# A change to a kernel

A Trainium2 kernel in Tile. Each change is traced through the code before it is run; then its result is given, and at the end why.

## The inputs

From the reference program:

~~~python
D_MODEL = 2048
BATCH = 1
SEQ = 256
DEPTH = 1
RWKV_HEAD_DIM = 64
RWKV_HEADS = (D_MODEL // 2) // RWKV_HEAD_DIM
RWKV_DIM = RWKV_HEADS * RWKV_HEAD_DIM
DECAY_LORA = 64
ICLR_LORA = 64
GATE_LORA = 160
ATTN_HEAD_DIM = 64
ATTN_Q_HEADS = (D_MODEL // 2) // ATTN_HEAD_DIM
ATTN_KV_HEADS = max(1, ATTN_Q_HEADS // 8)
ATTN_GROUP = ATTN_Q_HEADS // ATTN_KV_HEADS
WINDOW = 128
FFN_DIM = 4 * D_MODEL
NORM_EPS = 1e-6
RWKV_GN_EPS = 64e-5
N_BRANCHES = 2
RWKV_COLS = 3 * RWKV_DIM + DECAY_LORA + ICLR_LORA + GATE_LORA
ATTN_Q_COLS = ATTN_Q_HEADS * ATTN_HEAD_DIM
ATTN_KV_COLS = ATTN_KV_HEADS * ATTN_HEAD_DIM
ATTN_COLS = ATTN_Q_COLS + 2 * ATTN_KV_COLS
GATE_COLS = N_BRANCHES * D_MODEL
IN_COLS = RWKV_COLS + ATTN_COLS + GATE_COLS
kernel_name = "hybrid_rwkv7_swa_sink_alibi_block"
_first_inputs = setup_inputs
~~~

The reference program's inputs, by name, type and shape:

~~~text
x: float32 [1, 256, 2048]
c: float32 [1, 2048]
w_ada: float32 [1, 2048, 12288]
b_ada: float32 [1, 12288]
norm1_gain: float32 [1, 2048]
w_in: float32 [1, 2048, 8736]
b_in: float32 [1, 8736]
rwkv_mix: float32 [1, 3360]
rwkv_w0: float32 [1, 1024]
rwkv_w2: float32 [1, 64, 1024]
rwkv_a0: float32 [1, 1024]
rwkv_a2: float32 [1, 64, 1024]
rwkv_g2: float32 [1, 160, 1024]
rwkv_k_k: float32 [1, 1024]
rwkv_k_a: float32 [1, 1024]
rwkv_r_k: float32 [1, 16, 64]
rwkv_ln_w: float32 [1, 1024]
rwkv_ln_b: float32 [1, 1024]
attn_sinks: float32 [1, 16]
w_branch_rwkv: float32 [1, 1024, 2048]
w_branch_attn: float32 [1, 1024, 2048]
w_out: float32 [1, 2048, 2048]
norm2_gain: float32 [1, 2048]
w_up: float32 [1, 2048, 8192]
w_down: float32 [1, 8192, 2048]
final_gain: float32 [2048]
~~~

## The kernel

This version passes the check below. Parts that the changes do not touch are left out, as marked.

~~~python
import math
from contextlib import ExitStack
import numpy as np
import concourse.bass as bass
import concourse.tile as tile
from concourse import mybir
from concourse._compat import with_exitstack
F32 = mybir.dt.float32
F32R = mybir.dt.float32r
AF = mybir.ActivationFunctionType
ALU = mybir.AluOpType
AX = mybir.AxisListType
PSUM = bass.MemoryType.PSUM
P = 128
T = 256
D = 2048
KC = D // P
C = 1024
FFN = 4 * D
HQ = 16
WIN = 128
L = 64
RAWB = 3
NMM = 4
NSUM = 2
NG1 = 2
RATE_BG2 = 0.5
RATE_BG = 0.7
RATE_ADA = 1.0
RATE_ATT = 1.0
RATE_RW = 1.3
WAIT16 = 3
CSPLIT = 0
ASPLIT = 0
SEQ_ATT = 0
PE_SEGS = ()
NCH = T // L
NORM_EPS = 1e-6
GN_EPS = 64e-5
KAPPA = -math.exp(-0.5)
O_R, O_K, O_V, O_WD, O_GD = 0, 1024, 2048, 3072, 3200
O_Q, O_AK, O_GR, O_GA = 3360, 4384, 4640, 6688
K_ID, K_BO, K_MT, K_B2, K_LV, K_DI, K_RS, K_ON, K_I16 = 0, 128, 256, 384, 386, 450, 834, 1094, 1222
K_N = 1478
def _constants():
    k = np.zeros((P, K_N), np.float32)
    p = np.arange(P)
    k[:, K_ID:K_ID + P] = np.eye(P)
    k[:, K_BO:K_BO + P] = (p[:, None] // L) == (p[None, :] // L)
    s = (p % L)[:, None]
    t = np.arange(L)[None, :]
    k[:, K_MT:K_MT + L] = t > s
    k[:, K_MT + L:K_MT + 2 * L] = t >= s
    k[:, K_B2:K_B2 + 2] = (p[:, None] // L) == np.arange(2)[None, :]
    tt_, ss_ = s, t
    k[:, K_LV:K_LV + L] = (tt_ // 32 == ss_ // 32) & ((tt_ // 16) % 2 == 1) & ((ss_ // 16) % 2 == 0)
    k[:, K_I16:K_I16 + 256] = np.eye(16).reshape(1, -1)
    q = p[:, None]
    j = np.arange(P)[None, :]
    far = np.float32(1e30)
    own = np.where(q >= j, q - j, far)
    k[:, K_DI:K_DI + P] = own
    k[:, K_DI + 2 * P:K_DI + 3 * P] = own
    dp = q + WIN - j
    k[:, K_DI + P:K_DI + 2 * P] = np.where((dp >= 0) & (dp < WIN), dp, far)
    rs = np.ones((NCH, L + 1), np.float32)
    rs[:, 0] = 0
    k[:, K_RS:K_RS + NCH * (L + 1)] = rs.reshape(1, -1)
    k[:, K_ON:K_ON + P] = 1.0
    return k
@with_exitstack
def hybrid_block(ctx: ExitStack, tc, x, c, w_ada, b_ada, norm1_gain, w_in, b_in, rwkv_mix, rwkv_w0,
# ... lines 73 to 76 left out
    V, S, G, TE = nc.vector, nc.scalar, nc.gpsimd, nc.tensor
    const = ctx.enter_context(tc.tile_pool(name="const", bufs=1))
    wp = ctx.enter_context(tc.tile_pool(name="wp", bufs=2))
    hp = ctx.enter_context(tc.tile_pool(name="hp", bufs=1))
    mm = ctx.enter_context(tc.tile_pool(name="mm", bufs=NMM, space=PSUM))
    ax = ctx.enter_context(tc.tile_pool(name="ax", bufs=8 - NMM, space=PSUM))
    uid = [0]
    def nm(s):
        uid[0] += 1
        return f"{s}_{uid[0]}"
    def ps_mm():
        return mm.tile([P, 512], F32, tag="mm", name=nm("mm"))
    def ps_ax():
        return ax.tile([P, 512], F32, tag="ax", name=nm("ax"))
    kt = const.tile([P, K_N], F32, name="kt")
    nc.sync.dma_start(kt[:, 0:P], consts[:, 0:P])
    ident = kt[:, K_ID:K_ID + P]
    bones = kt[:, K_BO:K_BO + P]
    ones = kt[:, K_ON:K_ON + P]
    colA = const.tile([P, P], F32, name="colA")
    colB = const.tile([P, 72], F32, name="colB")
    colC = const.tile([P, 96], F32, name="colC")
    cpad = const.tile([P, KC, 32], F32, name="cpad")
    omm = const.tile([P, 27], F32, name="omm")
    bom = const.tile([P, 27], F32, name="bom")
    sc1 = const.tile([P, KC], F32, name="sc1")
    sh1 = const.tile([P, KC], F32, name="sh1")
    sc2 = const.tile([P, KC], F32, name="sc2")
    sh2 = const.tile([P, KC], F32, name="sh2")
    gtc = const.tile([P, 2 * KC], F32, name="gtc")
    kam = const.tile([P, 8], F32, name="kam")
    sinkb = const.tile([P, HQ], F32, name="sinkb")
    A_BR, A_BL, A_BQ, A_BK, A_BG, A_MX, A_ML, A_G1, A_C = 0, 24, 27, 35, 37, 69, 93, 96, 112
    B_W0, B_A0, B_KK, B_KA, B_RK, B_LW, B_LB, B_G2 = 0, 8, 16, 24, 32, 40, 48, 56
    mx_ctx = ExitStack()
    mx = mx_ctx.enter_context(tc.tile_pool(name="mx", bufs=1, reuse_waits="tile"))
    def tl(tag, shape=(T,), bufs=1, dt=F32):
        return mx.tile([P] + list(shape), dt, tag=tag, bufs=bufs, name=nm(tag))
    def ada_tile(seg, part, q):
        t = wp.tile([P, 4, 512], F32, tag="raw", bufs=RAWB, name=nm("ada"))
        nc.sync.dma_start(t[:], w_ada[q * 512:(q + 1) * 512, seg * D + part * 512:seg * D + (part + 1) * 512]
                          .rearrange("(a p) n -> p a n", p=P))
        return t
    rowA = tl("vt", (P,), 2)
    rowB = tl("bt", (P,), 2)
    rowC = tl("kt", (P,), 2)
    rowc = tl("vt", (P,), 2)
    G.memset(rowA[:], 0.0)
    G.memset(cpad[:], 0.0)
    def rows(dst, r0, src, n):
        S.dma_start(dst[r0:r0 + n, :], src.rearrange("(a b) -> a b", b=P))
    nc.sync.dma_start(rowc[0:16, :], c.rearrange("(a b) -> a b", b=P))
    ahead = [ada_tile(1, 0, q) for q in range(RAWB)]
    xt = [tl("tt", (D,), 2) for _ in range(2)]
    for tb in range(2):
        nc.sync.dma_start(xt[tb][:], x[tb * P:(tb + 1) * P, :])
    nc.sync.dma_start(kt[:, P:], consts[:, P:])
    rows(rowA, A_G1, norm1_gain, 16)
    rows(rowC, 0, b_ada, 96)
    rows(rowA, A_BR, b_in[0:3328], 26)
    S.dma_start(rowA[26:27, 0:32], b_in[3328:3360].rearrange("(a b) -> a b", a=1))
    rows(rowA, A_BQ, b_in[O_Q:O_Q + 42 * P], 42)
    rows(rowA, A_MX, rwkv_mix[0:3328], 26)
    S.dma_start(rowA[95:96, 0:32], rwkv_mix[3328:3360].rearrange("(a b) -> a b", a=1))
    for r0, src, n in ((B_W0, rwkv_w0, 8), (B_A0, rwkv_a0, 8), (B_KK, rwkv_k_k, 8),
                       (B_KA, rwkv_k_a, 8), (B_RK, rwkv_r_k, 8), (B_LW, rwkv_ln_w, 8),
                       (B_LB, rwkv_ln_b, 8), (B_G2, norm2_gain, 16)):
        rows(rowB, r0, src, n)
    S.dma_start(sinkb[:], attn_sinks.rearrange("(a b) -> a b", a=1).broadcast_to([P, HQ]))
    pc = ps_ax()
    TE.transpose(pc[:, 0:KC], rowc[0:KC, :], kt[0:KC, K_ID:K_ID + KC])
    S.activation(cpad[:, :, 0], pc[:, 0:KC], AF.Sigmoid)
    V.tensor_tensor(cpad[:, :, 0], cpad[:, :, 0], pc[:, 0:KC], op=ALU.mult)
    for row, colt, n in ((rowA, colA, P), (rowC, colC, 96), (rowB, colB, 72)):
        pa = ps_ax()
        TE.transpose(pa[:, 0:n], row[0:n, :], kt[0:n, K_ID:K_ID + n])
        V.tensor_copy(colt[:], pa[:, 0:n])
    V.tensor_scalar(kam[:], colB[:, B_KA:B_KA + 8], -1.0, 1.0, op0=ALU.mult, op1=ALU.add)
    V.tensor_scalar(omm[:], colA[:, A_MX:A_MX + 27], -1.0, 1.0, op0=ALU.mult, op1=ALU.add)
    V.tensor_tensor(bom[:], omm[:], colA[:, 0:27], op=ALU.mult)
    def ada_sum(acc, n, dst, c0, seg, gain):
        ps = ps_ax()
        for j in range(n):
            TE.matmul(ps[:, j:j + 1], lhsT=acc[:, j * P:(j + 1) * P], rhs=ones[:, 0:1], start=True, stop=True)
        o = dst[:, c0:c0 + n]
        V.tensor_tensor(o, ps[:, 0:n], colC[:, seg * KC + c0:seg * KC + c0 + n], op=ALU.add)
        if gain is not None:
            V.scalar_tensor_tensor(o, in0=o, scalar=1.0, in1=gain[:, c0:c0 + n], op0=ALU.add, op1=ALU.mult)
    def ada_pe(seg, part, dst, gain):
        pg = ps_ax()
        for q in range(4):
            t = ahead.pop(0) if ahead else ada_tile(seg, part, q)
            for a in range(4):
                TE.matmul(pg[32 * a:32 * a + 32, :], lhsT=cpad[:, 4 * q + a, :], rhs=t[:, a, :],
                          start=(q == 0), stop=(q == 3))
            yield
        acc = wp.tile([P, 512], F32, tag="acc", bufs=2, name=nm("acc"))
        S.copy(acc[:], pg[:])
        ada_sum(acc, 4, dst, 4 * part, seg, gain)
    def ada_dve(seg, part, dst, gain):
        acc = wp.tile([P, 512], F32, tag="acc", bufs=2, name=nm("acc"))
# ... lines 178 to 187 left out
        ada_sum(acc, 4, dst, 4 * part, seg, gain)
    def ada_vec(seg, dst, gain=None):
        for part in range(4):
            yield from (ada_pe if seg in PE_SEGS else ada_dve)(seg, part, dst, gain)
    def drain(g):
        for _ in g:
            pass
    def rows_of(dst, wide, cols):
        V.tensor_copy(wide[:], cols.unsqueeze(2).broadcast_to([P, KC, P]))
        for j in range(4):
            ps = ps_ax()
            for i in range(4):
                TE.matmul(ps[:, i * P:(i + 1) * P], lhsT=wide[:, 4 * j + i, :], rhs=ident, start=True, stop=True)
            S.copy(dst[:, j * 512:(j + 1) * 512], ps[:])
# ... lines 202 to 204 left out
    def advance(queue):
        while queue:
            try:
                next(queue[0])
                return
            except StopIteration:
                queue.pop(0)
    def pulse():
        for n, queue in (("bg", bg), ("att", att), ("rw", rw)):
            owed[n] += rate[n]
            while owed[n] >= 1.0:
                owed[n] -= 1.0
                advance(queue)
    def finish(queue):
        while queue:
            advance(queue)
    def split(raw, n, width):
        step = max(1, 1024 // width)
        for a in range(0, n, step):
            m = min(step, n - a)
            hi = wp.tile([P, m, width], F32R, tag="whi", bufs=4, name=nm("whi"))
            lo = wp.tile([P, m, width], F32R, tag="wlo", bufs=4, name=nm("wlo"))
            S.copy(hi[:], raw[:, a:a + m, :])
            V.tensor_tensor(lo[:], raw[:, a:a + m, :], hi[:].bitcast(F32), op=ALU.subtract)
            yield a, m, hi, lo
    def feed(w, k0, nk, cols, blocks, xh, xl, begin, end):
        width = sum(m for _, _, m in blocks)
        raw = wp.tile([P, nk, width], F32, tag="raw", bufs=RAWB, name=nm("raw"))
# ... lines 233 to 247 left out
    def cols_product(w, kblocks, c0, widths, xh, xl):
        ps = ps_mm()
        for k0 in range(0, kblocks, 8):
            feed(w, k0, 8, [(c0, sum(widths))], [(ps, j, m) for j, m in enumerate(widths)], xh, xl, 0, kblocks - 1)
        return ps
    def rows_product(w, kb0, kblocks, c0, uh, ul):
        pss = [ps_mm(), ps_ax()]
        wv = w.rearrange("(kc p) n -> p kc n", p=P)
        for k0 in range(0, kblocks, 4):
            raw = wp.tile([P, 4, 512], F32, tag="raw", bufs=RAWB, name=nm("raw"))
            nc.sync.dma_start(raw[:], wv[:, kb0 + k0:kb0 + k0 + 4, c0:c0 + 512])
            for a, n, hi, lo in split(raw, 4, 512):
                for kk in range(n):
                    k = k0 + a + kk
                    for tb in range(2):
                        sl = slice(tb * P, (tb + 1) * P)
                        for i, (uu, wt) in enumerate(((uh, hi), (uh, lo), (ul, hi))):
                            TE.matmul(pss[tb][:], lhsT=uu(k)[:, sl], rhs=wt[:, kk, :],
                                      start=(k == 0 and i == 0), stop=(k == kblocks - 1 and i == 2))
            pulse()
        return pss
    st_s = tl("m", (20,), 4)
    sq = hp.tile([P, 8, T], F32, tag="hA0", name="sq")[:].rearrange("p a b -> p (a b)")
    xn_ = [tl("ar", (4, T), 2) for _ in range(2)] + [tl(n, (2, T), 2) for n in ("vt", "bt") for _ in range(2)]
    def xnT(k, n=1):
        t, o = (xn_[k // 4], k % 4) if k < 8 else (xn_[2 + (k - 8) // 2], k % 2)
        return t[:, o:o + n, :].rearrange("p a b -> p (a b)")
    def rstd_of(dst, ss, n, eps):
        V.tensor_scalar(dst, ss, 1.0 / n, eps, op0=ALU.mult, op1=ALU.add)
        S.activation(dst, dst, AF.Sqrt)
        V.reciprocal(dst, dst)
    for tb in range(2):
        S.activation(sq, xt[tb][:], AF.Square, accum_out=st_s[:, tb:tb + 1])
    rstd_of(st_s[:, 2:4], st_s[:, 0:2], D, NORM_EPS)
    S.activation(xt[0][:], xt[0][:], AF.Copy, scale=st_s[:, 2:3])
    V.tensor_scalar(xt[1][:], xt[1][:], st_s[:, 3:4], None, op0=ALU.mult)
    for k2 in range(KC // 2):
        ps = ps_ax()
        for i in range(2):
            for tb in range(2):
                k = 2 * k2 + i
                TE.transpose(ps[:, i * T + tb * P:i * T + (tb + 1) * P], xt[tb][:, k * P:(k + 1) * P], ident)
        S.copy(xnT(2 * k2, 2), ps[:])
    def halves(what):
        ts = [[hp.tile([P, 8, T], F32R, tag=f"{n}{i}", name=nm(what)) for i in range(2)] for n in ("hA", "hB")]
        return [(lambda k, t=t: t[k // 8][:, k % 8, :]) for t in ts]
    hA, hB = halves("h")
    def flat(t, g=0):
        return t[:, 2 * g:2 * g + 2, :].rearrange("p a b -> p (a b)")
    def modulated(part):
        gemv = ada_pe if part == 0 else ada_dve
        yield from gemv(1, part, sc1, colA[:, A_G1:A_G1 + KC])
        yield from gemv(0, part, sh1, None)
        for k in range(4 * part, 4 * part + 4):
            t = xnT(k)
            V.tensor_scalar(t, t, sc1[:, k:k + 1], sh1[:, k:k + 1], op0=ALU.mult, op1=ALU.add)
            S.copy(hA(k), t)
            V.tensor_tensor(hB(k), t, hA(k).bitcast(F32), op=ALU.subtract)
    e_l, e_k, e_r, e_v, e_kv, e_q = [ps_mm() for _ in range(NMM)] + [ps_ax() for _ in range(6 - NMM)]
    kept = ((e_l, O_WD, e_kv, O_AK), (e_k, O_K, e_r, O_R), (e_v, O_V, e_q, O_Q))
    q8 = const.tile([P, 8], F32, name="q8")
    V.tensor_scalar(q8[:], colA[:, A_BQ:A_BQ + 8], 0.125, None, op0=ALU.mult)
    grd = tc.dram_tile([16, P, 2 * T], F32, name="grd")
    qd = tc.dram_tile([4, P, 2 * T], F32, name="qd")
    rkvd = tc.dram_tile([6, P, 2 * T], F32, name="rkvd")
# ... lines 313 to 317 left out
    rest = [(t_s1, 0), (t_s1, 1), (t_s2, 0), (t_s2, 1)] + rest
    def shifted(dst, ps, m, j):
        mix, om = colA[0:m, A_MX + j:A_MX + j + 1], omm[0:m, j:j + 1]
        S.activation(dst[:, 1:T], ps[:, 1:T], AF.Identity, bias=colA[0:m, j:j + 1], scale=om)
        S.activation(dst[:, 0:1], ps[:, 0:1], AF.Identity, bias=bom[0:m, j:j + 1], scale=om)
        V.scalar_tensor_tensor(dst[:, 1:T], in0=ps[:, 0:T - 1], scalar=mix, in1=dst[:, 1:T],
                               op0=ALU.mult, op1=ALU.add)
    tw = mx.tile([P, T], F32, name="tw")
    sgd = mx.tile([P, T], F32, name="sgd")
    sgd2 = mx.tile([32, T], F32, name="sgd2")
    HS = [slice(0, L), slice(L, 2 * L)]
    sbd = [[[mx.tile([P, P], F32, name=nm("sbd")) for _ in range(2)] for i in range(2)] for j in range(2)]
    for j in range(2):
        for i in range(2):
            for t in sbd[j][i]:
                G.memset(t[:], 0.0)
    def c4(t):
        return t.rearrange("p (c t) -> p c t", c=NCH)
    def chunk(c):
        return slice(c * L, (c + 1) * L)
    def zipped(gens):
        gens = list(gens)
        while gens:
            for g in list(gens):
                try:
                    next(g)
                except StopIteration:
                    gens.remove(g)
            yield
    yrd = tc.dram_tile([4, P, T], F32, name="yrd")
    yr, spilled = {}, set()
    A_RKV = (("k", 8), ("r", 0), ("v", 16))
    def prep(ss, st, scr):
# ... lines 351 to 355 left out
        for i in range(2):
            b = 2 * ss + i
            kT, rT, vT = [st["in"][:, n, i, :] for n in range(3)]
            p4 = tl("p4", (4 * T + NCH,), 2)
            aT, eN, kk = [p4[:, o * T:(o + 1) * T] for o in range(3)]
            eP = p4[:, 3 * T:].rearrange("p (c t) -> p c t", c=NCH)
            def col(o):
                return colB[:, o + b:o + b + 1]
            lw = tl("lw", (P,), 2)
            cl = slice(b * P, (b + 1) * P)
            nc.sync.dma_start(lw[0:L, :], rwkv_w2[:, cl])
            nc.sync.dma_start(lw[L:P, :], rwkv_a2[:, cl])
            p1 = ps_ax()
            TE.matmul(p1[:, 0:T], lhsT=lw[0:L, :], rhs=tw[0:L, :], start=True, stop=True)
            p2 = ps_ax()
            TE.matmul(p2[:, 0:T], lhsT=lw[L:P, :], rhs=tw[L:P, :], start=True, stop=True)
            G.memset(eP[:, :, 0:1], 0.0)
            S.activation(eP[:, :, 1:], c4(p1[:, 0:T]), AF.Sigmoid, bias=col(B_W0), scale=1.0)
            S.activation(aT, p2[:, 0:T], AF.Sigmoid, bias=col(B_A0), scale=1.0)
            yield
            S.activation(kk, kT, AF.Square, scale=col(B_KK))
            pn = ps_ax()
            for tb in range(2):
                TE.matmul(pn[:, 2 * tb:2 * tb + 2], lhsT=kk[:, tb * P:(tb + 1) * P], rhs=kt[:, K_B2:K_B2 + 2],
                          start=True, stop=True)
            rn = tl("rn", (4,), 2)
            V.tensor_scalar(rn[:], pn[:, 0:4], 1e-24, None, op0=ALU.max)
            S.activation(rn[:], rn[:], AF.Sqrt)
            V.reciprocal(rn[:], rn[:])
            rx = tl("yn", (4, L), 2)
            S.copy(rx[:], rn[:].unsqueeze(2).broadcast_to([P, 4, L]))
            cs = tl("cs", (NCH, L + 1), 2)
            V.tensor_tensor_scan(cs[:].rearrange("p c t -> p (c t)"), data0=kt[:, K_RS:K_RS + NCH * (L + 1)],
                                 data1=p4[:, 3 * T:], initial=0.0,
                                 op0=ALU.mult, op1=ALU.add)
            gi = g4[:, i, :]
            V.tensor_copy(gi[:, 0:NCH], cs[:, :, 32])
            V.tensor_tensor(cs[:], cs[:], gi[:, 0:NCH].unsqueeze(2).broadcast_to([P, NCH, L + 1]), op=ALU.subtract)
            S.activation(eP, cs[:], AF.Exp, scale=KAPPA)
            S.activation(c4(eN), cs[:, :, 1:], AF.Exp, scale=-KAPPA)
            V.tensor_tensor(gi[:, 4:7], cs[:, 0:3, L], gi[:, 1:4], op=ALU.add)
            S.activation(gi[:, 4:7], gi[:, 4:7], AF.Exp, scale=KAPPA)
            yield
            pn = ps_ax()
            for tb in range(2):
                TE.matmul(pn[:, tb * P:(tb + 1) * P],
                          lhsT=rx[:, 2 * tb:2 * tb + 2, :].rearrange("p a b -> p (a b)"), rhs=ident,
                          start=True, stop=True)
            V.scalar_tensor_tensor(kk, in0=kT, scalar=col(B_KK), in1=pn[:, 0:T], op0=ALU.mult, op1=ALU.mult)
            km = tl("km", (T,), 2)
            S.activation(km[:], aT, AF.Identity, bias=kam[:, b:b + 1], scale=col(B_KA))
            V.tensor_tensor(km[:], km[:], kT, op=ALU.mult)
            V.tensor_tensor(ar[:, i, :, 0, :], c4(kk), eP[:, :, 0:L], op=ALU.mult)
            bn = tl("cs", (T,), 2)
            V.scalar_tensor_tensor(bn[:], in0=kk, scalar=-1.0, in1=aT, op0=ALU.mult, op1=ALU.mult)
            V.tensor_tensor(bn[:], bn[:], eN, op=ALU.mult)
            ke = eN
            V.tensor_tensor(ke, km[:], eN, op=ALU.mult)
            V.tensor_tensor(ar[:, i, :, 1, :], c4(rT), eP[:, :, 1:], op=ALU.mult)
            V.scalar_tensor_tensor(km[:], in0=rT, scalar=col(B_RK), in1=km[:], op0=ALU.mult, op1=ALU.mult)
            yield
            while "sums" not in spilled:
                print("wait sums")
                yield
            if i == 0:
                st["tt"] = tt = tl("tt", (8, 2, P), 2)
            mt = kt[:, K_MT:K_MT + P].rearrange("p (o n) -> p o n", o=1).broadcast_to([P, NCH, P])
            for h in range(2):
                pT = ps_ax()
                for c in range(NCH):
                    cp, p = c // 2, c % 2
                    a2 = ar[HS[h], i, c].rearrange("p a b -> p (a b)")
# ... lines 428 to 477 left out
        for _ in range(WAIT16):
            yield
    U8 = range(8)
    def levels(st, dd):
        tt = st["tt"]
        W = dd[:, 8:12].rearrange("p a x n -> p (a x) n")
# ... lines 484 to 491 left out
        for x_ in range(2):
# ... lines 493 to 516 left out
    def chain(j, st, dd):
# ... lines 518 to 520 left out
        for c in range(NCH):
            cp, p = c // 2, c % 2
            R = HS[p]
# ... lines 524 to 545 left out
            for i in range(2):
# ... lines 547 to 572 left out
                if c:
                    TE.matmul(pR[R, 320:320 + P], lhsT=ar[:, i, c, 1, :], rhs=Sm[:], start=False,
                              stop=True, skip_group_check=True)
                S.copy(y[R, i, cp, :], pR[R, 320:320 + P])
            yield
    def norm(ss, st):
        y = st["y"][:].rearrange("p i c n -> p i (c n)")
        for i in range(2):
            b = 2 * ss + i
            bs = tl("bs", (NCH, 6), 2)
            mv = tl("mv", (NCH, 2), 2)
            for c in range(NCH):
                V.bn_stats(bs[:, c, :], y[:, i, chunk(c)])
                V.bn_aggr(mv[:, c, :], bs[:, c, :])
            rd = tl("rd", (NCH,), 2)
            V.tensor_scalar(rd[:], mv[:, :, 1], GN_EPS, None, op0=ALU.add)
            S.activation(rd[:], rd[:], AF.Sqrt)
            V.reciprocal(rd[:], rd[:])
            for c in range(NCH):
                V.tensor_scalar(y[:, i, chunk(c)], y[:, i, chunk(c)], mv[:, c, 0:1], rd[:, c:c + 1],
                                op0=ALU.subtract, op1=ALU.mult)
            lg = tl("lg", (2, P), 2)
            cl = slice(b * P, (b + 1) * P)
            nc.sync.dma_start(lg[:, 0, :], rwkv_g2[0:P, cl])
            nc.sync.dma_start(lg[0:32, 1, :], rwkv_g2[P:P + 32, cl])
            yield
            pF = ps_ax()
            for cp in range(2):
                TE.transpose(pF[:, cp * P:(cp + 1) * P], y[:, i, cp * P:(cp + 1) * P], ident)
            TE.matmul(pF[:, T:], lhsT=lg[:, 0, :], rhs=sgd[:], start=True, stop=False)
            TE.matmul(pF[:, T:], lhsT=lg[0:32, 1, :], rhs=sgd2[:], start=False, stop=True)
            yo = tl("yn", (T,), 2)
            S.activation(yo[:], pF[:, 0:T], AF.Identity, bias=colB[:, B_LB + b:B_LB + b + 1],
# ... lines 606 to 613 left out
    def split_y(b, yo):
        S.copy(yr["hi"][:, b, :], yo)
        V.tensor_tensor(yr["lo"][:, b, :], yo, yr["hi"][:, b, :].bitcast(F32), op=ALU.subtract)
    def rwkv(in0, in1):
        inp, last = [in0, in1], []
        for ss in (0, 2):
# ... lines 620 to 644 left out
    kd = mx.tile([P, 2, T], F32, name="kd")
    vtok = mx.tile([P, 2, P], F32, name="vtok")
    yad = tc.dram_tile([8, P, T], F32, name="yad")
    def attention(qb, qT):
# ... lines 649 to 663 left out
        def m2(i):
            return m[:, 4 * i:4 * i + 4].rearrange("p (o h) -> p o h", o=2)
        V.tensor_tensor(m2(0), m2(0), sk, op=ALU.max)
        V.tensor_scalar(m[:, 4:8], m[:, 0:4], -1.0, None, op0=ALU.mult)
        V.tensor_tensor(m2(2), sk, m2(0), op=ALU.subtract)
# ... lines 669 to 703 left out
        yield
    def pair(q2, qT=None):
        if qT is None:
            qT = tl("qa", (2, T), 2)
            nc.sync.dma_start(flat(qT), qd[q2])
        two = [attention(2 * q2 + i, qT[:, i]) for i in range(2)]
        if SEQ_ATT:
            for g in two:
                yield from g
        else:
            yield from zipped(two)
    def begin_heads():
        shifted(tw, e_l[:, 0:T], P, 24)
        S.activation(tw[0:L, :], tw[0:L, :], AF.Tanh)
        shifted(sgd, e_l[:, T:2 * T], P, 25)
        S.activation(sgd[:], sgd[:], AF.Sigmoid)
        in0, in1 = [tl("in", (3, 2, T), 2) for _ in range(2)]
        for n, ((_, a_b), e) in enumerate(zip(A_RKV, (e_k, e_r, e_v))):
            for i in range(2):
                shifted(in0[:, n, i, :], e[:, i * T:(i + 1) * T], P, a_b + i)
        for n, (_, a_b) in enumerate(A_RKV):
# ... lines 725 to 728 left out
    def begin_attention():
        kvf = tl("sT", (2, T), 2)
        for i in range(2):
            S.activation(kvf[:, i, :], e_kv[:, i * T:(i + 1) * T], AF.Identity,
                         bias=colA[:, A_BK + i:A_BK + i + 1], scale=1.0)
        q0 = tl("qa", (2, T), 2)
        for i in range(2):
            S.activation(q0[:, i, :], e_q[:, i * T:(i + 1) * T], AF.Identity, bias=q8[:, i:i + 1], scale=0.125)
        for kv in range(2):
            for hh in range(2):
                G.tensor_copy(kd[HS[hh], kv, :], kvf[HS[kv], 0, :])
        ps = ps_ax()
        for kb in range(2):
            TE.transpose(ps[:, kb * P:(kb + 1) * P], kvf[:, 1, kb * P:(kb + 1) * P], ident)
        S.copy(vtok[:].rearrange("p a b -> p (a b)"), ps[:, 0:2 * P])
        for q2 in range(4):
            att.append(pair(q2, q0 if q2 == 0 else None))
    drain(modulated(0))
    def gate_out(g, t, src):
        for i in range(2):
            bc = A_BG + 2 * g + i
            S.activation(t[:, i, :], src[:, i * T:(i + 1) * T], AF.Sigmoid, bias=colA[:, bc:bc + 1], scale=1.0)
        nc.sync.dma_start(grd[g], flat(t))
    for part in range(4):
        k0 = 4 * part
        if part < 3:
            bg.append(modulated(part + 1))
            rate["bg"] = RATE_ADA
        for p0, c0, p1, c1 in kept:
            feed(w_in, k0, 4, [(c0, 256), (c1, 256)], [(p, j, P) for p in (p0, p1) for j in range(2)],
                 hA, hB, 0, KC - 1)
        for g2 in range(0, len(sums), 2):
            two = sums[g2:g2 + 2]
            ps = [ps_ax() for _ in two]
            feed(w_in, k0, 4, [(c, 256) for _, c in two], [(p, j, P) for p in ps for j in range(2)],
                 hA, hB, k0, k0 + 3)
# ... lines 765 to 790 left out
    def gates(g):
        ps = cols_product(w_in, KC, O_GR + g * 256, [P, P], hA, hB)
        gate_out(g, tl("gr", (2, T), 3), ps)
    def keyed(ss):
        for n, (_, a_b) in enumerate(A_RKV):
            ps = cols_product(w_in, KC, (O_K, O_R, O_V)[n] + ss * 256, [P, P], hA, hB)
            t = tl("gr", (2, T), 3)
            for i in range(2):
                shifted(t[:, i, :], ps[:, i * T:(i + 1) * T], P, a_b + 2 * ss + i)
            nc.sync.dma_start(rkvd[3 * (ss - 2) + n], flat(t))
            spilled.add((ss, n))
    spilled.add("sums")
    rate["bg"] = RATE_BG
    left = list(range(NSUM, 16))
# ... lines 805 to 807 left out
    keyed(3)
    ps = cols_product(w_in, KC, O_WD + 256, [32], hA, hB)
    shifted(sgd2, ps[0:32, 0:T], 32, 26)
    S.activation(sgd2[:], sgd2[:], AF.Sigmoid)
    for g in left[NG1:]:
        gates(g)
    print("att left", len(att))
    finish(att)
    yh, yl = halves("ya")
    for q2 in range(4):
        t = tl("qa", (2, T), 2)
        nc.sync.dma_start(t[:], yad[2 * q2:2 * q2 + 2].rearrange("b p t -> p b t"))
        for i in range(2):
            S.copy(yh(2 * q2 + i), t[:, i, :])
            V.tensor_tensor(yl(2 * q2 + i), t[:, i, :], yh(2 * q2 + i).bitcast(F32), op=ALU.subtract)
    for g in range(8):
        t = tl("gr", (2, T), 3)
        nc.sync.dma_start(flat(t), grd[8 + g])
        ps = cols_product(w_branch_attn, 8, g * 256, [P, P], yh, yl)
        V.tensor_tensor(flat(t), ps[:], flat(t), op=ALU.mult)
        nc.sync.dma_start(mad[g], flat(t))
    rate["bg"] = RATE_BG2
    print("rw left", len(rw))
# ... lines 831 to 833 left out
    for g in range(8):
        t = tl("gr", (2, T), 3)
        nc.sync.dma_start(flat(t), grd[g])
        ma = tl("sT", (2, T), 2)
        nc.sync.dma_start(flat(ma), mad[g])
        ps = cols_product(w_branch_rwkv, 8, g * 256, [P, P], yh, yl)
        o = flat(t)
        V.tensor_tensor(o, ps[:], o, op=ALU.mult)
        V.tensor_tensor(o, o, flat(ma), op=ALU.add)
        for i in range(2):
            k = 2 * g + i
            S.copy(mhi(k), t[:, i, :])
            V.tensor_tensor(mlo(k), t[:, i, :], mhi(k).bitcast(F32), op=ALU.subtract)
    mx_ctx.close()
    ml = ctx.enter_context(tc.tile_pool(name="ml", bufs=1, reuse_waits="tile"))
    x1 = ml.tile([P, 2, D], F32, name="x1")
    for tb in range(2):
        nc.sync.dma_start(x1[:, tb, :], x[tb * P:(tb + 1) * P, :])
    acc = ml.tile([P, 2, D], F32, name="accd")
    x1T = ml.tile([P, KC, T], F32, tag="ug", bufs=2, name="x1T")
    wide = ml.tile([P, KC, P], F32, tag="fg", name="wide1")
    gt1 = ml.tile([P, D], F32, tag="gt", name="gt1")
    rows_of(gt1, wide, gtc[:, 0:KC])
    ss2 = ml.tile([P, 16], F32, name="ss2")
    for cg in range(4):
        pss = rows_product(w_out, 0, KC, cg * 512, mhi, mlo)
        print('bg left', len(bg)) if cg == 3 else None
        cs_ = slice(cg * 512, (cg + 1) * 512)
        for tb in range(2):
            t = ml.tile([P, 512], F32, tag="tt", bufs=2, name=nm("tt"))
            V.tensor_tensor(t[:], pss[tb][:], gt1[:, cs_], op=ALU.mult)
            V.tensor_tensor(x1[:, tb, cs_], x1[:, tb, cs_], t[:], op=ALU.add)
            S.activation(t[:], x1[:, tb, cs_], AF.Square, accum_out=ss2[:, tb * 4 + cg:tb * 4 + cg + 1])
        for k2 in range(2):
            ps = ps_ax()
            for i in range(2):
                k = cg * 4 + k2 * 2 + i
                for tb in range(2):
                    TE.transpose(ps[:, i * T + tb * P:i * T + (tb + 1) * P], x1[:, tb, k * P:(k + 1) * P], ident)
            k = cg * 4 + k2 * 2
            S.copy(x1T[:, k:k + 2, :].rearrange("p a b -> p (a b)"), ps[:])
    finish(bg)
    V.tensor_reduce(ss2[:, 8:10], ss2[:, 0:8].rearrange("p (a b) -> p a b", a=2), axis=AX.X, op=ALU.add)
    rstd_of(ss2[:, 10:12], ss2[:, 8:10], D, NORM_EPS)
    rb = ml.tile([P, 2, P], F32, name="rb")
    S.copy(rb[:], ss2[:, 10:12].unsqueeze(2).broadcast_to([P, 2, P]))
    ps = ps_ax()
    for tb in range(2):
        TE.matmul(ps[:, tb * P:(tb + 1) * P], lhsT=rb[:, tb, :], rhs=ident, start=True, stop=True)
    rbc = ml.tile([P, T], F32, name="rbc")
    S.copy(rbc[:], ps[:, 0:T])
    hA, hB = halves("h2")
    for k in range(KC):
        V.scalar_tensor_tensor(x1T[:, k, :], in0=x1T[:, k, :], scalar=sc2[:, k:k + 1], in1=rbc[:],
                               op0=ALU.mult, op1=ALU.mult)
        S.activation(hA(k), x1T[:, k, :], AF.Identity, bias=sh2[:, k:k + 1], scale=1.0)
        V.scalar_tensor_tensor(hB(k), in0=x1T[:, k, :], scalar=sh2[:, k:k + 1],
                               in1=hA(k).bitcast(F32), op0=ALU.add, op1=ALU.subtract)
    bg.append(ada_vec(5, gtc[:, KC:]))
    rate['bg'] = 0.4
    NG = 8
    def up(g):
        u = ml.tile([P, 2, 8, T], F32R, tag="ug", bufs=2, name=nm("u"))
        for c2 in range(4):
            ps = cols_product(w_up, KC, g * 1024 + c2 * 256, [P, P], hA, hB)
            t = ml.tile([P, 512], F32, tag="tt", bufs=2, name=nm("tt"))
            uh = u[:, 0, 2 * c2:2 * c2 + 2, :].rearrange("p a b -> p (a b)")
            ul = u[:, 1, 2 * c2:2 * c2 + 2, :].rearrange("p a b -> p (a b)")
            S.activation(t[:], ps[:], AF.Relu)
            V.tensor_tensor(t[:], t[:], t[:], op=ALU.mult)
            S.copy(uh, t[:])
            V.tensor_tensor(ul, t[:], uh.bitcast(F32), op=ALU.subtract)
        return u
    def down(g, u):
        for cg in range(4):
            cs_ = slice(cg * 512, (cg + 1) * 512)
            pss = rows_product(w_down, g * 8, 8, cg * 512, *[(lambda k, a=a: u[:, a, k, :]) for a in range(2)])
            for tb in range(2):
                if g == 0:
                    S.copy(acc[:, tb, cs_], pss[tb][:])
                else:
                    V.tensor_tensor(acc[:, tb, cs_], acc[:, tb, cs_], pss[tb][:], op=ALU.add)
                if g == NG - 1:
                    o = acc[:, tb, cs_]
                    V.tensor_tensor(o, o, gt2[:, cs_], op=ALU.mult)
                    V.tensor_tensor(o, o, x1[:, tb, cs_], op=ALU.add)
                    t = ml.tile([P, 512], F32, tag="tt", bufs=2, name=nm("tt"))
                    S.activation(t[:], o, AF.Square, accum_out=ss2[:, tb * 4 + cg:tb * 4 + cg + 1])
                    V.tensor_tensor(o, o, fg[:, cs_], op=ALU.mult)
    prev = up(0)
    for g in range(NG):
        nxt = up(g + 1) if g + 1 < NG else None
        if g == NG - 2:
            finish(bg)
            wide = ml.tile([P, KC, P], F32, tag="fg", name="wide2")
            gt2 = ml.tile([P, D], F32, tag="gt", name="gt2")
            rows_of(gt2, wide, gtc[:, KC:])
            fg = ml.tile([P, D], F32, tag="fg", name="fg")
            nc.sync.dma_start(fg[:], final_gain.rearrange("(a b) -> a b", a=1).broadcast_to([P, D]))
        down(g, prev)
        prev = nxt
    V.tensor_reduce(ss2[:, 8:10], ss2[:, 0:8].rearrange("p (a b) -> p a b", a=2), axis=AX.X, op=ALU.add)
    rstd_of(ss2[:, 12:14], ss2[:, 8:10], D, NORM_EPS)
    for tb in range(2):
        for hf in range(2):
            cs_ = slice(hf * 1024, (hf + 1) * 1024)
            if hf:
                S.activation(acc[:, tb, cs_], acc[:, tb, cs_], AF.Copy, scale=ss2[:, 12 + tb:13 + tb])
            else:
                V.tensor_scalar(acc[:, tb, cs_], acc[:, tb, cs_], ss2[:, 12 + tb:13 + tb], None, op0=ALU.mult)
            nc.sync.dma_start(out[tb * P:(tb + 1) * P, cs_], acc[:, tb, cs_])
_INS = ['x', 'c', 'w_ada', 'b_ada', 'norm1_gain', 'w_in', 'b_in', 'rwkv_mix', 'rwkv_w0', 'rwkv_w2',
        'rwkv_a0', 'rwkv_a2', 'rwkv_g2', 'rwkv_k_k', 'rwkv_k_a', 'rwkv_r_k', 'rwkv_ln_w', 'rwkv_ln_b',
        'attn_sinks', 'w_branch_rwkv', 'w_branch_attn', 'w_out', 'norm2_gain', 'w_up', 'w_down',
        'final_gain']
def kernel(**inputs):
# ... lines 950 to 953 left out
    for name in _INS:
# ... lines 955 to 961 left out
        args.append(nc.dram_tensor(f"in_{name}_dram", a.shape, mybir.dt.from_np(a.dtype), kind="ExternalInput").ap())
    k = _constants()
    arrays["consts_dram"] = k
    args.append(nc.dram_tensor("consts_dram", k.shape, F32, kind="ExternalInput").ap())
    args.append(nc.dram_tensor("out_0_dram", (T, D), F32, kind="ExternalOutput").ap())
# ... lines 967 to 971 left out
~~~

## The check

Each version is built for the chip and then run in the instruction-level simulator with its race detector on. The run must end, and the outputs must be finite and agree with the reference within bounds. A version can fail by a data race, a semaphore race, a deadlock, NaN or inf, wrong values, a read of memory that it has not written, or a refusal by the build. The simulator fills memory that was never written with NaN and refuses most reads of bytes that still belong to an earlier tile. Tile gives a tile its slot at its first write; tiles of one tag take their slots in the order in which the code first writes them, while other ready work may be reordered; a deadlock over slots is found when the kernel is built.

## Change 1, to the kernel above

~~~diff
--- before.py
+++ after.py
@@ -7,6 +7,7 @@
 from concourse._compat import with_exitstack
 F32 = mybir.dt.float32
 F32R = mybir.dt.float32r
+I32 = mybir.dt.int32
 AF = mybir.ActivationFunctionType
 ALU = mybir.AluOpType
 AX = mybir.AxisListType
@@ -28,6 +29,7 @@
 RATE_BG = 0.7
 RATE_ADA = 1.0
 RATE_ATT = 1.0
+NFIRST = 7
 RATE_RW = 1.3
 WAIT16 = 3
 CSPLIT = 0
@@ -40,7 +42,7 @@
 KAPPA = -math.exp(-0.5)
 O_R, O_K, O_V, O_WD, O_GD = 0, 1024, 2048, 3072, 3200
 O_Q, O_AK, O_GR, O_GA = 3360, 4384, 4640, 6688
-K_ID, K_BO, K_MT, K_B2, K_LV, K_DI, K_RS, K_ON, K_I16 = 0, 128, 256, 384, 386, 450, 834, 1094, 1222
+K_ID, K_ON, K_BO, K_MT, K_B2, K_LV, K_DI, K_RS, K_I16 = 0, 128, 256, 384, 512, 514, 578, 962, 1222
 K_N = 1478
 def _constants():
     k = np.zeros((P, K_N), np.float32)
@@ -89,13 +91,13 @@
     def ps_ax():
         return ax.tile([P, 512], F32, tag="ax", name=nm("ax"))
     kt = const.tile([P, K_N], F32, name="kt")
-    nc.sync.dma_start(kt[:, 0:P], consts[:, 0:P])
+    nc.sync.dma_start(kt[:, 0:2 * P], consts[:, 0:2 * P])
     ident = kt[:, K_ID:K_ID + P]
     bones = kt[:, K_BO:K_BO + P]
     ones = kt[:, K_ON:K_ON + P]
     colA = const.tile([P, P], F32, name="colA")
     colB = const.tile([P, 72], F32, name="colB")
-    colC = const.tile([P, 96], F32, name="colC")
+    colC = const.tile([P, 112], F32, name="colC")
     cpad = const.tile([P, KC, 32], F32, name="cpad")
     omm = const.tile([P, 27], F32, name="omm")
     bom = const.tile([P, 27], F32, name="bom")
@@ -124,36 +126,29 @@
     G.memset(rowA[:], 0.0)
     G.memset(cpad[:], 0.0)
     def rows(dst, r0, src, n):
-        S.dma_start(dst[r0:r0 + n, :], src.rearrange("(a b) -> a b", b=P))
+        G.dma_start(dst[r0:r0 + n, :], src.rearrange("(a b) -> a b", b=P))
     nc.sync.dma_start(rowc[0:16, :], c.rearrange("(a b) -> a b", b=P))
     ahead = [ada_tile(1, 0, q) for q in range(RAWB)]
     xt = [tl("tt", (D,), 2) for _ in range(2)]
     for tb in range(2):
         nc.sync.dma_start(xt[tb][:], x[tb * P:(tb + 1) * P, :])
-    nc.sync.dma_start(kt[:, P:], consts[:, P:])
-    rows(rowA, A_G1, norm1_gain, 16)
     rows(rowC, 0, b_ada, 96)
+    rows(rowC, 96, norm1_gain, 16)
     rows(rowA, A_BR, b_in[0:3328], 26)
-    S.dma_start(rowA[26:27, 0:32], b_in[3328:3360].rearrange("(a b) -> a b", a=1))
+    G.dma_start(rowA[26:27, 0:32], b_in[3328:3360].rearrange("(a b) -> a b", a=1))
     rows(rowA, A_BQ, b_in[O_Q:O_Q + 42 * P], 42)
     rows(rowA, A_MX, rwkv_mix[0:3328], 26)
-    S.dma_start(rowA[95:96, 0:32], rwkv_mix[3328:3360].rearrange("(a b) -> a b", a=1))
+    G.dma_start(rowA[95:96, 0:32], rwkv_mix[3328:3360].rearrange("(a b) -> a b", a=1))
     for r0, src, n in ((B_W0, rwkv_w0, 8), (B_A0, rwkv_a0, 8), (B_KK, rwkv_k_k, 8),
                        (B_KA, rwkv_k_a, 8), (B_RK, rwkv_r_k, 8), (B_LW, rwkv_ln_w, 8),
                        (B_LB, rwkv_ln_b, 8), (B_G2, norm2_gain, 16)):
         rows(rowB, r0, src, n)
-    S.dma_start(sinkb[:], attn_sinks.rearrange("(a b) -> a b", a=1).broadcast_to([P, HQ]))
+    G.dma_start(sinkb[:], attn_sinks.rearrange("(a b) -> a b", a=1).broadcast_to([P, HQ]))
     pc = ps_ax()
     TE.transpose(pc[:, 0:KC], rowc[0:KC, :], kt[0:KC, K_ID:K_ID + KC])
-    S.activation(cpad[:, :, 0], pc[:, 0:KC], AF.Sigmoid)
+    S.activation(cpad[:, :, 0], pc[:, 0:KC], AF.Tanh, scale=0.5)
+    V.tensor_scalar(cpad[:, :, 0], cpad[:, :, 0], 1.0, 0.5, op0=ALU.add, op1=ALU.mult)
     V.tensor_tensor(cpad[:, :, 0], cpad[:, :, 0], pc[:, 0:KC], op=ALU.mult)
-    for row, colt, n in ((rowA, colA, P), (rowC, colC, 96), (rowB, colB, 72)):
-        pa = ps_ax()
-        TE.transpose(pa[:, 0:n], row[0:n, :], kt[0:n, K_ID:K_ID + n])
-        V.tensor_copy(colt[:], pa[:, 0:n])
-    V.tensor_scalar(kam[:], colB[:, B_KA:B_KA + 8], -1.0, 1.0, op0=ALU.mult, op1=ALU.add)
-    V.tensor_scalar(omm[:], colA[:, A_MX:A_MX + 27], -1.0, 1.0, op0=ALU.mult, op1=ALU.add)
-    V.tensor_tensor(bom[:], omm[:], colA[:, 0:27], op=ALU.mult)
     def ada_sum(acc, n, dst, c0, seg, gain):
         ps = ps_ax()
         for j in range(n):
@@ -272,13 +267,34 @@
     def xnT(k, n=1):
         t, o = (xn_[k // 4], k % 4) if k < 8 else (xn_[2 + (k - 8) // 2], k % 2)
         return t[:, o:o + n, :].rearrange("p a b -> p (a b)")
-    def rstd_of(dst, ss, n, eps):
-        V.tensor_scalar(dst, ss, 1.0 / n, eps, op0=ALU.mult, op1=ALU.add)
-        S.activation(dst, dst, AF.Sqrt)
-        V.reciprocal(dst, dst)
+    def rsqrt(y, x_, t, steps=3):
+        V.tensor_scalar(t.bitcast(I32), x_.bitcast(I32), 1, None, op0=ALU.arith_shift_right)
+        V.tensor_scalar(y.bitcast(I32), t.bitcast(I32), -1, 0x5f3759df, op0=ALU.mult, op1=ALU.add)
+        for _ in range(steps):
+            V.tensor_tensor(t, y, y, op=ALU.mult)
+            V.scalar_tensor_tensor(t, in0=t, scalar=-0.5, in1=x_, op0=ALU.mult, op1=ALU.mult)
+            V.scalar_tensor_tensor(y, in0=t, scalar=1.5, in1=y, op0=ALU.add, op1=ALU.mult)
+    def rstd_of(dst, ss, n, eps, t):
+        V.tensor_scalar(ss, ss, 1.0 / n, eps, op0=ALU.mult, op1=ALU.add)
+        rsqrt(dst, ss, t)
+    def modulated(part):
+        gemv = ada_pe if part == 0 else ada_dve
+        yield from gemv(1, part, sc1, colC[:, 96:96 + KC])
+        yield from gemv(0, part, sh1, None)
+        for k in range(4 * part, 4 * part + 4):
+            t = xnT(k)
+            V.tensor_scalar(t, t, sc1[:, k:k + 1], sh1[:, k:k + 1], op0=ALU.mult, op1=ALU.add)
+            S.copy(hA(k), t)
+            V.tensor_tensor(hB(k), t, hA(k).bitcast(F32), op=ALU.subtract)
+    first = modulated(0)
+    for _ in range(NFIRST):
+        next(first)
+    pa = ps_ax()
+    TE.transpose(pa[:, 0:112], rowC[0:112, :], kt[0:112, K_ID:K_ID + 112])
+    V.tensor_copy(colC[:], pa[:, 0:112])
     for tb in range(2):
         S.activation(sq, xt[tb][:], AF.Square, accum_out=st_s[:, tb:tb + 1])
-    rstd_of(st_s[:, 2:4], st_s[:, 0:2], D, NORM_EPS)
+    rstd_of(st_s[:, 2:4], st_s[:, 0:2], D, NORM_EPS, st_s[:, 4:6])
     S.activation(xt[0][:], xt[0][:], AF.Copy, scale=st_s[:, 2:3])
     V.tensor_scalar(xt[1][:], xt[1][:], st_s[:, 3:4], None, op0=ALU.mult)
     for k2 in range(KC // 2):
@@ -294,19 +310,9 @@
     hA, hB = halves("h")
     def flat(t, g=0):
         return t[:, 2 * g:2 * g + 2, :].rearrange("p a b -> p (a b)")
-    def modulated(part):
-        gemv = ada_pe if part == 0 else ada_dve
-        yield from gemv(1, part, sc1, colA[:, A_G1:A_G1 + KC])
-        yield from gemv(0, part, sh1, None)
-        for k in range(4 * part, 4 * part + 4):
-            t = xnT(k)
-            V.tensor_scalar(t, t, sc1[:, k:k + 1], sh1[:, k:k + 1], op0=ALU.mult, op1=ALU.add)
-            S.copy(hA(k), t)
-            V.tensor_tensor(hB(k), t, hA(k).bitcast(F32), op=ALU.subtract)
     e_l, e_k, e_r, e_v, e_kv, e_q = [ps_mm() for _ in range(NMM)] + [ps_ax() for _ in range(6 - NMM)]
     kept = ((e_l, O_WD, e_kv, O_AK), (e_k, O_K, e_r, O_R), (e_v, O_V, e_q, O_Q))
     q8 = const.tile([P, 8], F32, name="q8")
-    V.tensor_scalar(q8[:], colA[:, A_BQ:A_BQ + 8], 0.125, None, op0=ALU.mult)
     grd = tc.dram_tile([16, P, 2 * T], F32, name="grd")
     qd = tc.dram_tile([4, P, 2 * T], F32, name="qd")
     rkvd = tc.dram_tile([6, P, 2 * T], F32, name="rkvd")
@@ -370,20 +376,20 @@
             p2 = ps_ax()
             TE.matmul(p2[:, 0:T], lhsT=lw[L:P, :], rhs=tw[L:P, :], start=True, stop=True)
             G.memset(eP[:, :, 0:1], 0.0)
-            S.activation(eP[:, :, 1:], c4(p1[:, 0:T]), AF.Sigmoid, bias=col(B_W0), scale=1.0)
-            S.activation(aT, p2[:, 0:T], AF.Sigmoid, bias=col(B_A0), scale=1.0)
+            S.activation(eP[:, :, 1:], c4(p1[:, 0:T]), AF.Tanh, bias=col(B_W0), scale=0.5)
+            V.tensor_scalar(eP[:, :, 1:], eP[:, :, 1:], 1.0, 0.5, op0=ALU.add, op1=ALU.mult)
+            S.activation(aT, p2[:, 0:T], AF.Tanh, bias=col(B_A0), scale=0.5)
             yield
             S.activation(kk, kT, AF.Square, scale=col(B_KK))
             pn = ps_ax()
             for tb in range(2):
                 TE.matmul(pn[:, 2 * tb:2 * tb + 2], lhsT=kk[:, tb * P:(tb + 1) * P], rhs=kt[:, K_B2:K_B2 + 2],
                           start=True, stop=True)
-            rn = tl("rn", (4,), 2)
-            V.tensor_scalar(rn[:], pn[:, 0:4], 1e-24, None, op0=ALU.max)
-            S.activation(rn[:], rn[:], AF.Sqrt)
-            V.reciprocal(rn[:], rn[:])
+            rn = tl("rn", (12,), 2)
+            V.tensor_scalar(rn[:, 4:8], pn[:, 0:4], 1e-24, None, op0=ALU.max)
+            rsqrt(rn[:, 0:4], rn[:, 4:8], rn[:, 8:12])
             rx = tl("yn", (4, L), 2)
-            S.copy(rx[:], rn[:].unsqueeze(2).broadcast_to([P, 4, L]))
+            S.copy(rx[:], rn[:, 0:4].unsqueeze(2).broadcast_to([P, 4, L]))
             cs = tl("cs", (NCH, L + 1), 2)
             V.tensor_tensor_scan(cs[:].rearrange("p c t -> p (c t)"), data0=kt[:, K_RS:K_RS + NCH * (L + 1)],
                                  data1=p4[:, 3 * T:], initial=0.0,
@@ -407,8 +413,8 @@
             V.tensor_tensor(km[:], km[:], kT, op=ALU.mult)
             V.tensor_tensor(ar[:, i, :, 0, :], c4(kk), eP[:, :, 0:L], op=ALU.mult)
             bn = tl("cs", (T,), 2)
-            V.scalar_tensor_tensor(bn[:], in0=kk, scalar=-1.0, in1=aT, op0=ALU.mult, op1=ALU.mult)
-            V.tensor_tensor(bn[:], bn[:], eN, op=ALU.mult)
+            V.scalar_tensor_tensor(bn[:], in0=aT, scalar=1.0, in1=kk, op0=ALU.add, op1=ALU.mult)
+            V.scalar_tensor_tensor(bn[:], in0=bn[:], scalar=-0.5, in1=eN, op0=ALU.mult, op1=ALU.mult)
             ke = eN
             V.tensor_tensor(ke, km[:], eN, op=ALU.mult)
             V.tensor_tensor(ar[:, i, :, 1, :], c4(rT), eP[:, :, 1:], op=ALU.mult)
@@ -584,10 +590,9 @@
             for c in range(NCH):
                 V.bn_stats(bs[:, c, :], y[:, i, chunk(c)])
                 V.bn_aggr(mv[:, c, :], bs[:, c, :])
-            rd = tl("rd", (NCH,), 2)
-            V.tensor_scalar(rd[:], mv[:, :, 1], GN_EPS, None, op0=ALU.add)
-            S.activation(rd[:], rd[:], AF.Sqrt)
-            V.reciprocal(rd[:], rd[:])
+            rd = tl("rd", (3 * NCH,), 2)
+            V.tensor_scalar(rd[:, 4:8], mv[:, :, 1], GN_EPS, None, op0=ALU.add)
+            rsqrt(rd[:, 0:4], rd[:, 4:8], rd[:, 8:12])
             for c in range(NCH):
                 V.tensor_scalar(y[:, i, chunk(c)], y[:, i, chunk(c)], mv[:, c, 0:1], rd[:, c:c + 1],
                                 op0=ALU.subtract, op1=ALU.mult)
@@ -716,7 +721,8 @@
         shifted(tw, e_l[:, 0:T], P, 24)
         S.activation(tw[0:L, :], tw[0:L, :], AF.Tanh)
         shifted(sgd, e_l[:, T:2 * T], P, 25)
-        S.activation(sgd[:], sgd[:], AF.Sigmoid)
+        S.activation(sgd[:], sgd[:], AF.Tanh, scale=0.5)
+        V.tensor_scalar(sgd[:], sgd[:], 1.0, 0.5, op0=ALU.add, op1=ALU.mult)
         in0, in1 = [tl("in", (3, 2, T), 2) for _ in range(2)]
         for n, ((_, a_b), e) in enumerate(zip(A_RKV, (e_k, e_r, e_v))):
             for i in range(2):
@@ -743,11 +749,24 @@
         S.copy(vtok[:].rearrange("p a b -> p (a b)"), ps[:, 0:2 * P])
         for q2 in range(4):
             att.append(pair(q2, q0 if q2 == 0 else None))
-    drain(modulated(0))
+    drain(first)
+    nc.sync.dma_start(kt[:, 2 * P:], consts[:, 2 * P:])
+    for row, colt, n in ((rowA, colA, P), (rowB, colB, 72)):
+        pa = ps_ax()
+        TE.transpose(pa[:, 0:n], row[0:n, :], kt[0:n, K_ID:K_ID + n])
+        V.tensor_copy(colt[:], pa[:, 0:n])
+    bgh = const.tile([P, 32], F32, name="bgh")
+    V.tensor_scalar(bgh[:], colA[:, A_BG:A_BG + 32], 0.5, None, op0=ALU.mult)
+    V.tensor_scalar(colB[:, B_W0:B_W0 + 16], colB[:, B_W0:B_W0 + 16], 0.5, None, op0=ALU.mult)
+    V.tensor_scalar(colB[:, B_KA:B_KA + 8], colB[:, B_KA:B_KA + 8], 0.5, None, op0=ALU.mult)
+    V.tensor_scalar(kam[:], colB[:, B_KA:B_KA + 8], -1.0, 1.0, op0=ALU.mult, op1=ALU.add)
+    V.tensor_scalar(omm[:], colA[:, A_MX:A_MX + 27], -1.0, 1.0, op0=ALU.mult, op1=ALU.add)
+    V.tensor_tensor(bom[:], omm[:], colA[:, 0:27], op=ALU.mult)
+    V.tensor_scalar(q8[:], colA[:, A_BQ:A_BQ + 8], 0.125, None, op0=ALU.mult)
     def gate_out(g, t, src):
         for i in range(2):
-            bc = A_BG + 2 * g + i
-            S.activation(t[:, i, :], src[:, i * T:(i + 1) * T], AF.Sigmoid, bias=colA[:, bc:bc + 1], scale=1.0)
+            bc = 2 * g + i
+            S.activation(t[:, i, :], src[:, i * T:(i + 1) * T], AF.Tanh, bias=bgh[:, bc:bc + 1], scale=0.5)
         nc.sync.dma_start(grd[g], flat(t))
     for part in range(4):
         k0 = 4 * part
@@ -808,7 +827,8 @@
     keyed(3)
     ps = cols_product(w_in, KC, O_WD + 256, [32], hA, hB)
     shifted(sgd2, ps[0:32, 0:T], 32, 26)
-    S.activation(sgd2[:], sgd2[:], AF.Sigmoid)
+    S.activation(sgd2[:], sgd2[:], AF.Tanh, scale=0.5)
+    V.tensor_scalar(sgd2[:], sgd2[:], 1.0, 0.5, op0=ALU.add, op1=ALU.mult)
     for g in left[NG1:]:
         gates(g)
     print("att left", len(att))
@@ -824,7 +844,7 @@
         t = tl("gr", (2, T), 3)
         nc.sync.dma_start(flat(t), grd[8 + g])
         ps = cols_product(w_branch_attn, 8, g * 256, [P, P], yh, yl)
-        V.tensor_tensor(flat(t), ps[:], flat(t), op=ALU.mult)
+        V.scalar_tensor_tensor(flat(t), in0=flat(t), scalar=1.0, in1=ps[:], op0=ALU.add, op1=ALU.mult)
         nc.sync.dma_start(mad[g], flat(t))
     rate["bg"] = RATE_BG2
     print("rw left", len(rw))
@@ -838,7 +858,7 @@
         nc.sync.dma_start(flat(ma), mad[g])
         ps = cols_product(w_branch_rwkv, 8, g * 256, [P, P], yh, yl)
         o = flat(t)
-        V.tensor_tensor(o, ps[:], o, op=ALU.mult)
+        V.scalar_tensor_tensor(o, in0=o, scalar=1.0, in1=ps[:], op0=ALU.add, op1=ALU.mult)
         V.tensor_tensor(o, o, flat(ma), op=ALU.add)
         for i in range(2):
             k = 2 * g + i
@@ -853,6 +873,7 @@
     x1T = ml.tile([P, KC, T], F32, tag="ug", bufs=2, name="x1T")
     wide = ml.tile([P, KC, P], F32, tag="fg", name="wide1")
     gt1 = ml.tile([P, D], F32, tag="gt", name="gt1")
+    V.tensor_scalar(gtc[:, 0:KC], gtc[:, 0:KC], 0.5, None, op0=ALU.mult)
     rows_of(gt1, wide, gtc[:, 0:KC])
     ss2 = ml.tile([P, 16], F32, name="ss2")
     for cg in range(4):
@@ -874,7 +895,7 @@
             S.copy(x1T[:, k:k + 2, :].rearrange("p a b -> p (a b)"), ps[:])
     finish(bg)
     V.tensor_reduce(ss2[:, 8:10], ss2[:, 0:8].rearrange("p (a b) -> p a b", a=2), axis=AX.X, op=ALU.add)
-    rstd_of(ss2[:, 10:12], ss2[:, 8:10], D, NORM_EPS)
+    rstd_of(ss2[:, 10:12], ss2[:, 8:10], D, NORM_EPS, ss2[:, 14:16])
     rb = ml.tile([P, 2, P], F32, name="rb")
     S.copy(rb[:], ss2[:, 10:12].unsqueeze(2).broadcast_to([P, 2, P]))
     ps = ps_ax()
@@ -933,7 +954,7 @@
         down(g, prev)
         prev = nxt
     V.tensor_reduce(ss2[:, 8:10], ss2[:, 0:8].rearrange("p (a b) -> p a b", a=2), axis=AX.X, op=ALU.add)
-    rstd_of(ss2[:, 12:14], ss2[:, 8:10], D, NORM_EPS)
+    rstd_of(ss2[:, 12:14], ss2[:, 8:10], D, NORM_EPS, ss2[:, 14:16])
     for tb in range(2):
         for hf in range(2):
             cs_ = slice(hf * 1024, (hf + 1) * 1024)
~~~

### Trace

1. Hunks in the diff's order.
- `I32`, `NFIRST = 7`: new names.
- `K_*`: offsets in `kt` move; `K_ON` goes to 128.
- First `kt` load takes 256 columns; `colC` grows from 96 to 112 columns.
- `rows`, `sinkb` and the single-row loads go from `S` to `G` queues; `norm1_gain` goes to `rowC` rows 96..111; the rest of `kt` loads later.
- `cpad` sigmoid becomes tanh; the three row transposes and `kam`, `omm`, `bom` leave this place.
- `rsqrt` and a new `rstd_of`; `modulated` moves up; `first` is advanced `NFIRST` times; then `pa` (tag `ax`) and the `colC` copy.
- `q8` is computed later.
- `prep`: tanh, `rn` 12 wide, new `bn`. `norm`: `rd` 12 wide.
- `sgd`, `sgd2`, gates: tanh. After `drain(first)`: late `kt` load, `colA`, `colB`, `bgh` and derived columns.
- Products use `(gate + 1) * ps`; `gtc[:, 0:KC]` is halved; `rstd_of` gets scratch `ss2[:, 14:16]`.

2. Is the new constant layout free of overlap? Widths give ID 0..127, ON 128..255, BO 256..383, MT 384..511, B2 512..513, LV 514..577, DI 578..961, RS 962..1221, I16 1222..1477. `K_N = 1478`. The early load covers ID and ON, which serve the transposes and `ones[:, 0:1]` in `ada_sum`. The printed readers of the other columns, in `prep`, are traced after the late load.

3. Does the `cpad` arithmetic hold? tanh(x/2), plus 1, times 0.5 is sigmoid(x), and the next line multiplies by x. Only column 0 of each 32 is rewritten; `G.memset(cpad[:], 0.0)` covers the rest. `tensor_scalar` in SBUF on `V` is legal, and the multiply has one PSUM input.

4. Where does `first` stand after seven `next` calls? `ada_pe` has `for q in range(4):` with `yield` inside it.
- Call 1: `modulated(0)` enters `ada_pe(1, 0, sc1, colC[:, 96:112])`, takes `pg`, does q=0 with `ahead.pop(0)`, yields.
- Calls 2 and 3: q=1 and q=2, which empty `ahead`.
- Call 4: q=3, with a new `ada_tile(1, 0, 3)`, yields.
- Call 5: leaves the loop. It traces `acc`, `S.copy(acc[:], pg[:])` and `ada_sum(acc, 4, dst, 0, 1, gain)`, then enters `ada_pe(0, 0, sh1, None)`, does q=0, yields.
- Calls 6 and 7: q=1 and q=2 of segment 0.
So the whole `ada_sum` of segment 1 is traced in call 5, inside the `NFIRST` loop.

5. Who has written `colC` by call 5? `ada_sum` issues `V.tensor_tensor(o, ps[:, 0:n], colC[:, seg * KC + c0:seg * KC + c0 + n], op=ALU.add)`: columns 16..19. It then issues `V.scalar_tensor_tensor(o, ..., in1=gain[:, c0:c0 + n], ...)`: columns 96..99 of `colC`. The removed loop held the early write, `V.tensor_copy(colt[:], pa[:, 0:n])` for `(rowC, colC, 96)`. The only replacement is `V.tensor_copy(colC[:], pa[:, 0:112])`, which stands after `for _ in range(NFIRST): next(first)`. No other printed line writes `colC`, and nothing is left out between these lines.

6. Could the scheduler put the copy ahead of the reads? Dependencies follow the traced order. The copy traced after the reads is a write after a read, so it is ordered behind them; no read-after-write edge exists that would hold the reads back. With `NFIRST` at 4 the generator would stand before `ada_sum`; 7 carries it through. The read on `V` therefore meets a `const` tile with no earlier write on every schedule. Its bytes are unwritten, and the tile has no slot yet because its first write comes later. This is a read of memory never written.

7. Does late binding hurt elsewhere? `modulated` names `hA` and `hB`, assigned later by `halves("h")`. Its k loop first runs in `drain(first)`, after that assignment. `xnT`, `sc1` and `sh1` exist when used, and `xnT(0..3)` is written by the `S.copy` loop before the drain.

8. Does keeping `rowA` and `rowB` longer stall slots? Tag `vt` has two slots: `rowA` and `rowc`. `xn_[2]` can take that of `rowc`; `xn_[3]` (k=10, 11, hence k2=5) needs that of `rowA`, now read last by the transpose after `drain(first)`. Likewise `xn_[5]` (k2=7) needs that of `rowB`. The copies for k2=5 and k2=7 thus hold two of the four `ax` slots. The second `pg` holds a third until its `S.copy`, and the fourth takes k2=6 and then the `ada_sum` tile. After these are evacuated, `pa` for `rowA` has a slot, and its transpose needs only `rowA` and `ident`. That releases k2=5, provided that ready work passes the blocked copies, which the check's description permits. No certain cycle follows.

9. Is `rowC` complete for its transpose? 96 rows of `b_ada` plus 16 of `norm1_gain` give 112, and the transpose reads `rowC[0:112, :]`. `rowA` rows 96..127 keep the memset zeros, so its 128-row transpose reads written bytes. The SWDGE loads are plain copies; the Trainium skill's DMA page lists simple DMAs from GpSimd as legal.

10. Is `rsqrt` sound? The shift by 1 works on int32 bits; the second line computes `-t + 0x5f3759df`. The Trainium skill's Vector page says integers are exact only below 2^24, so the seed loses low mantissa bits, a relative error near 1e-5, far less than the seed's own. Three Newton steps, `y * (1.5 - 0.5 x y²)`, remove it. For x = 1e-24, y is near 1e12 and y² near 1e24, within fp32. Slices are disjoint: `rn` 0:4, 4:8, 8:12; `rd` the same; `st_s` 0:2, 2:4, 4:6; `ss2` 8:10, 10:12 or 12:14, and 14:16.

11. Do the halved biases agree? `colB` 0..15 (W0 and A0) are halved for tanh with scale 0.5. `km` is 1 − ka/2 + (ka/2)·tanh = 1 − ka + ka·a. `bn` is −0.5·(1 + tanh)·kk·eN, equal to the old −kk·a·eN. `eP`, `sgd` and `sgd2` are mapped back to sigmoid by `+1, *0.5`. Gates store tanh, products use 1 + tanh = 2·sigmoid, and both branches are scaled alike, so the 0.5 on `gtc[:, 0:KC]` cancels the 2 through the linear `w_out`. `bgh` has 32 columns, indexed 0..31. Each `scalar_tensor_tensor` there has one PSUM input.

12. Left-out lines, such as the remainder of `prep` and the few before `rest`, cannot put a `colC` write ahead of call 5.

13. Weighing. The slot stall of step 8 is only possible, while the `colC` read of steps 4 to 6 is certain on every schedule and is the earliest in the program. Forecast: the version fails by the read of unwritten `colC` in `ada_sum` during the fifth `next(first)`. A NaN in `sc1` would be its consequence if the read itself were let through.

Verdict before the run: it reads memory that it has not written, or goes out of bounds (chance of passing: 4 in 100).

### Result

The version read memory that it had not written, or went out of bounds.

~~~text
RuntimeError: Attempt to read data for sbuf tensor colC_74 (id: 9) accessed memory that's uninitialized
~~~

## Trying a fix

Steps 4 to 6 found this fault. The uninitialized `colC_74` is read by `ada_sum` in the fifth of `NFIRST = 7` calls, before `V.tensor_copy(colC[:], pa[:, 0:112])`. A repair has to trace the fill before that read; moving it ahead of the loop keeps the seven advances.

~~~diff
--- before.py
+++ after.py
@@ -287,10 +287,10 @@
             S.copy(hA(k), t)
             V.tensor_tensor(hB(k), t, hA(k).bitcast(F32), op=ALU.subtract)
+    pa = ps_ax()
+    TE.transpose(pa[:, 0:112], rowC[0:112, :], kt[0:112, K_ID:K_ID + 112])
+    V.tensor_copy(colC[:], pa[:, 0:112])
     first = modulated(0)
     for _ in range(NFIRST):
         next(first)
-    pa = ps_ax()
-    TE.transpose(pa[:, 0:112], rowC[0:112, :], kt[0:112, K_ID:K_ID + 112])
-    V.tensor_copy(colC[:], pa[:, 0:112])
     for tb in range(2):
         S.activation(sq, xt[tb][:], AF.Square, accum_out=st_s[:, tb:tb + 1])
~~~

The copy now precedes every read of `colC`, and its sources `rowC` and the early part of `kt` are loaded by lines traced earlier, so the read is ordered behind the write. The `ax` count grows by nothing. The remaining risk is the slot stall over `rowA` and `rowB`, whose late transposes must pass blocked copies, and a fault in left-out lines. Both weigh less than the certain cure. Chance of passing: 80 in 100.

The patched version passed the check.

The run confirms that the `colC` fill ahead of the loop is enough for the check; the patched version was not run on a chip. The patch cures the fault and keeps `NFIRST = 7`. It gives up the place of the `rowC` transpose behind the first products of `ada_pe`. The fill could also stand after the fourth call, with the other three behind it.

## Why change 1 failed

The deciding rule comes from the code and the message: a read traced before the only write gets no edge from it, and the write is ordered behind it. Before the change, the row loop filled the tile ahead of any generator call. By the code a chip would be harmed too (not run): bias and gain for `sc1` columns 0 to 3 would be whatever SBUF held.

The trace in hindsight. The decision fell in steps 4 to 6. Recounted: columns 16..19 and 96..99, three tiles in `ahead`, and the constant layout ending at 1477 all hold. Step 6's remark that the tile "has no slot yet" rests on the slot rule, and the message does not confirm it. The slot stall of step 8 was left as "only possible"; the patched version keeps the late `rowA` and `rowB` transposes, builds and passes, so that doubt closes for this version. The `rsqrt` and tanh scaling pass within the check's bounds, though no run tested them alone. Step 5's "nothing is left out between these lines" holds only from the `NFIRST` loop to the copy. Step 12's conclusion holds by the message, which found the bytes unwritten, but the print alone does not prove it: left-out lines 202 to 204 stand between the making of `colC` and call five.

To carry over. When a change advances a generator by a fixed number of `next` calls ahead of a moved load or copy, count the yields to see which reads are traced before that write.
